# A change to a kernel

A Trainium2 kernel in Tile for eight cores. Each change is traced through the code before it is run; then its result is given, and at the end why.

## The inputs

From the reference program:

~~~python
D_MODEL = 1024
BATCH = 1
SEQ = 1024
DEPTH = 1
GDN_HEADS = 4
GDN_HEAD_DIM = 128
GDN_WIDTH = GDN_HEADS * GDN_HEAD_DIM
GDN_CONV = 4
GDN_CHUNK = 64
DIL_HEADS = 8
DIL_HEAD_DIM = 64
DIL_WIDTH = DIL_HEADS * DIL_HEAD_DIM
DIL_PATTERNS = ((128, 1), (512, 4), (2048, 16))
BAND_BLOCK = 128
MIX_WIDTH = GDN_WIDTH + DIL_WIDTH
IN_COLS = 3 * GDN_WIDTH + GDN_WIDTH + 2 * GDN_HEADS + 3 * DIL_WIDTH
D_FF = 2816
FFN_CONV = 3
EPS = 1e-6
kernel_name = "hymba_gdn_dilated_convffn"
_drawn_inputs = setup_float32
def setup_float32(seed: int = 0) -> dict:
    key = jax.random.key(0)
    ks = jax.random.split(key, 14)
    f32 = jnp.float32
    x = jax.random.normal(ks[0], (BATCH, SEQ, D_MODEL), f32)
    norm1_w = 1.0 + 0.02 * jax.random.normal(ks[1], (DEPTH, D_MODEL), f32)
    w_in = jax.random.normal(ks[2], (DEPTH, D_MODEL, IN_COLS), f32) * D_MODEL ** -0.5
    conv_qkv_w = jax.random.normal(ks[3], (DEPTH, GDN_CONV, 3 * GDN_WIDTH), f32) * GDN_CONV ** -0.5
    a_log = jnp.log(jax.random.uniform(ks[4], (DEPTH, GDN_HEADS), f32, 1.0, 16.0))
    dt = jnp.exp(jax.random.uniform(ks[5], (DEPTH, GDN_HEADS), f32, math.log(1e-3), math.log(1e-1)))
    dt_bias = dt + jnp.log(-jnp.expm1(-dt))
    gdn_norm_w = 1.0 + 0.02 * jax.random.normal(ks[6], (DEPTH, GDN_HEAD_DIM), f32)
    w_out = jax.random.normal(ks[7], (DEPTH, MIX_WIDTH, D_MODEL), f32) * MIX_WIDTH ** -0.5
    norm2_w = 1.0 + 0.02 * jax.random.normal(ks[8], (DEPTH, D_MODEL), f32)
    w_up = jax.random.normal(ks[9], (DEPTH, D_MODEL, 2 * D_FF), f32) * D_MODEL ** -0.5
    ffn_conv_w = jax.random.normal(ks[10], (DEPTH, FFN_CONV, 2 * D_FF), f32) * FFN_CONV ** -0.5
    w_down = jax.random.normal(ks[11], (DEPTH, D_FF, D_MODEL), f32) * D_FF ** -0.5
    final_norm_w = 1.0 + 0.02 * jax.random.normal(ks[12], (D_MODEL,), f32)
    return {"x": x, "norm1_w": norm1_w, "w_in": w_in, "conv_qkv_w": conv_qkv_w,
            "a_log": a_log, "dt_bias": dt_bias, "gdn_norm_w": gdn_norm_w, "w_out": w_out,
            "norm2_w": norm2_w, "w_up": w_up, "ffn_conv_w": ffn_conv_w, "w_down": w_down,
            "final_norm_w": final_norm_w}
def setup_float32(seed=0):
    import zlib
    import numpy as np
    out = dict(_drawn_inputs(seed))
    spreads = {}
    factors = {'norm1_w': 3.633, 'gdn_norm_w': 6.476, 'norm2_w': 12.03, 'final_norm_w': 8.342}
    for name, (base, spread) in spreads.items():
        noise = np.random.default_rng([zlib.crc32(name.encode()), seed]).standard_normal(out[name].shape)
        drawn = base * np.exp(spread * noise) if base else spread * noise
        out[name] = __import__('jax').numpy.asarray(drawn.astype(out[name].dtype))
    for name, factor in factors.items():
        out[name] = (out[name] * factor).astype(out[name].dtype)
    return out
def setup_inputs():
    return {k: jnp.asarray(v).astype(jnp.bfloat16) for k, v in setup_float32(0).items()}
~~~

## The kernel

This version passes the check below.

~~~python
import numpy as np
import ml_dtypes
from concourse import bass, mybir
from concourse.kernels.custom_comms.mesh import tile_mesh_allgather_device, tile_mesh_alltoall_device
BF = mybir.dt.bfloat16
F32 = mybir.dt.float32
ACT = mybir.ActivationFunctionType
OP = mybir.AluOpType
GROUPS = [list(range(8))]
NC1 = 5
def input_shard_spec():
    return {}
def _consts():
    p = np.arange(128)[:, None]
    f = np.arange(128)[None, :]
    ident = (p == f).astype(np.float32)
    ones = np.ones((128, 128), np.float32)
    levels = []
    for e in range(7):
        s = 1 << e
        levels.append(((p // (2 * s) == f // (2 * s)) & ((p // s) % 2 == 0) & ((f // s) % 2 == 1)).astype(np.float32))
    def strip_block(d, transposed):
        q, k = (f, p) if transposed else (p, f)
        dist = 128 * d + q - k
        c = (dist <= 128).astype(np.float32) + ((dist % 4 == 0) & (dist <= 512)) + (dist % 16 == 0)
        c = np.where(dist >= 0, c, 0)
        return np.where(c > 0, np.log(np.maximum(c, 1)), -1e30).astype(np.float32)
    s1 = np.concatenate([strip_block(d, False) for d in range(7, -1, -1)], 1)
    s2 = np.concatenate([strip_block(d, True) for d in range(8)], 1)
    small = np.concatenate([ident, ones, -ident], 1).astype(ml_dtypes.bfloat16)
    lev = np.concatenate(levels, 1).astype(ml_dtypes.bfloat16)
    strips = np.concatenate([s1, s2], 1).astype(ml_dtypes.bfloat16)
    tri = (f >= p).astype(np.float32)
    dec = np.where(f >= p, 0.0, -1e30).astype(np.float32)
    f32c = np.concatenate([tri, dec], 1).astype(np.float32)
    flags = np.zeros((8, 128, 4), np.float32)
    for c in range(8):
        flags[c, :, 0] = c % 2
        flags[c, :, 1] = 1 - c % 2
    return small, lev, strips, f32c, flags
def kernel(tc, ins, outs):
    nc = tc.nc
    V, A, G, T, SP = nc.vector, nc.scalar, nc.gpsimd, nc.tensor, nc.sync
    pid = nc.partition_id()
    h = pid // 2
    half = pid % 2
    c_small, c_lev, c_strips, c_f32, c_flags = _consts()
    d_small = nc.inline_tensor(c_small, name="c_small")
    d_lev = nc.inline_tensor(c_lev, name="c_lev")
    d_strips = nc.inline_tensor(c_strips, name="c_strips")
    d_f32 = nc.inline_tensor(c_f32, name="c_f32")
    d_flags = nc.inline_tensor(c_flags, name="c_flags")
    x = ins["x"][0]
    w_in = ins["w_in"][0].rearrange("(k p) f -> p k f", p=128)
    P = tc.alloc_tile_pool(name="persist", bufs=1, side="left")
    wo = P.tile([128, 8, 1024], BF, name="wo")
    wu1 = P.tile([128, 8, 2, NC1 * 256], BF, name="wu1")
    cs = P.tile([128, 384], BF, name="cs")
    ident, ones, nident = cs[:, 0:128], cs[:, 128:256], cs[:, 256:384]
    xres = P.tile([128, 8, 130], BF, name="xres")
    fw = P.tile([128, 1024], BF, name="fw")
    prm = P.tile([128, 32], F32, name="prm")
    fcw = P.tile([128, 3, 44], F32, name="fcw")
    eps = P.tile([128, 2], F32, name="eps")
    recv = P.tile([128, 8, 260], BF, name="recv")
    V.memset(eps[:, 0:1], 1e-6)
    V.memset(eps[:, 1:2], -0.5 * float(np.log(128.0)))
    Q = tc.alloc_tile_pool(name="ph1b", bufs=1, side="left")
    Z = tc.alloc_tile_pool(name="ph1a", bufs=1, side="right")
    PS = tc.alloc_tile_pool(name="ps", bufs=1, space=bass.MemoryType.PSUM)
    def bank(name, dt=F32, tag="b"):
        return PS.tile([128, 512 if dt == F32 else 1024], dt, name=name, tag=tag, bufs={"b": 5, "d": 2, "n": 1}[tag])
    def dbank(name, dt=F32):
        return bank(name, dt, "d")
    def nbank(name, dt=F32):
        return bank(name, dt, "n")
    def after(a, b):
        dep = mybir.DependencyInfo(mybir.DependencyClass.NoSync, mybir.DependencyReason.SCHED_ONLY)
        tc.add_manual_dep(a.ins, b.ins.name, dep, reason="table order")
        return a
    xT = Z.tile([128, 8, 1040], BF, name="xT")
    W = Z.tile([128, 4, 8, 128], BF, name="W")
    Wd = Z.tile([128, 8, 3, 64], BF, name="Wd")
    Wba = Z.tile([128, 8, 8], BF, name="Wba")
    raw1 = Z.tile([16, 128], BF, name="raw1")
    raw2 = Z.tile([13, 128], BF, name="raw2")
    rawf = Z.tile([44, 3, 128], BF, name="rawf")
    flg = Q.tile([128, 4], F32, name="flg")
    lev = Q.tile([128, 7, 128], BF, name="lev")
    strips = Q.tile([128, 2, 1024], BF, name="strips")
    f32c = Q.tile([128, 2, 128], F32, name="f32c")
    tri, dec = f32c[:, 0, :], f32c[:, 1, :]
    ab = Z.tile([128, 2], BF, name="ab")
    onef = Z.tile([1, 4], F32, name="onef")
    for k in range(8):
        SP.dma_start(out=xT[:, k, 16:1040], in_=x[:, k * 128 : (k + 1) * 128], transpose=True)
    A.dma_start(out=raw1[0:8, :], in_=ins["norm1_w"][0].rearrange("(a b) -> a b", b=128))
    A.dma_start(out=cs[:], in_=d_small[:, :])
    for s in (1, 0, 2, 3):
        A.dma_start(out=W[:, s, :, :], in_=w_in[:, :, bass.ds(h * 128 + s * 512, 128)])
    nle = A.preload_act_table_set("natural_log_exp_and_others")
    G.dma_start(out=raw1[8:16, :], in_=ins["norm2_w"][0].rearrange("(a b) -> a b", b=128))
    G.dma_start(out=Wba[:], in_=w_in[:, :, 2048:2056])
    for s in range(3):
        G.dma_start(out=raw2[4 * s : 4 + 4 * s, :], in_=ins["conv_qkv_w"][0][:, bass.ds(h * 128 + s * 512, 128)])
    G.dma_start(out=raw2[12:13, :], in_=ins["gdn_norm_w"][:, :])
    G.dma_start(out=flg[:], in_=d_flags[bass.ds(pid, 1), :, :].rearrange("o p f -> (o p) f"))
    G.dma_start(out=ab[:, 0:1], in_=ins["a_log"][:, bass.ds(h, 1)].to_broadcast([128, 1]))
    G.dma_start(out=ab[:, 1:2], in_=ins["dt_bias"][:, bass.ds(h, 1)].to_broadcast([128, 1]))
    pay = Q.tile([128, 9, 260], BF, name="pay")
    G.memset(pay[:], 0.0)
    V.memset(xT[:, :, 0:16], 0.0)
    V.memset(onef[:], 1.0)
    for s in range(3):
        SP.dma_start(out=Wd[:, :, s, :], in_=w_in[:, :, bass.ds(2056 + s * 512 + pid * 64, 64)])
    SP.dma_start(out=f32c[:], in_=d_f32[:, :].rearrange("p (a b) -> p a b", a=2))
    SP.dma_start(out=lev[:], in_=d_lev[:, :].rearrange("p (a b) -> p a b", a=7))
    SP.dma_start(out=strips[:], in_=d_strips[:, :].rearrange("p (a b) -> p a b", a=2))
    SP.dma_start(out=rawf[:], in_=ins["ffn_conv_w"][0].rearrange("t (f p) -> f t p", p=128))
    prev = []
    def bulk(out, in_):
        d = SP.dma_start(out=out, in_=in_)
        prev.append(d)
        if len(prev) > 2:
            dep = mybir.DependencyInfo(mybir.DependencyClass.Sync, mybir.DependencyReason.DATA)
            tc.add_manual_dep(d.ins, prev[-3].ins.name, dep, reason="two weight loads in flight")
    wo_src = ins["w_out"][0].rearrange("(k p) f -> p k f", p=128)
    for c in range(4):
        bulk(wo[:, 2 * c : 2 * c + 2, :], wo_src[:, 2 * c : 2 * c + 2, :])
    wu_src = ins["w_up"][0].rearrange("(k p) f -> p k f", p=128)
    for c in range(NC1):
        for o in range(2):
            bulk(wu1[:, :, o, c * 256 : (c + 1) * 256], wu_src[:, :, o * 2816 + c * 256 : o * 2816 + (c + 1) * 256])
    n1, n2 = prm[:, 0:8], prm[:, 8:16]
    wz = Z.tile([128, 512], BF, name="wz")
    V.memset(wz[:], 0.0)
    dm = nbank("dm")
    for i in range(14):
        T.matmul(dm[:], wz[:, 0:128], wz[:], start=True, stop=True)
    tp = dbank("tp_prm", BF)
    T.transpose(tp[:, 0:16], raw1[:, :], ident[0:16, 0:16])
    V.tensor_copy(prm[:, 0:16], tp[:, 0:16])
    dg = Z.tile([128, 12, 128], BF, name="dg")
    xg = Z.tile([128, 8, 512], BF, name="xg")
    xh = Z.tile([128, 8, 4], BF, name="xh")
    Ws = Z.tile([128, 8, 192], BF, name="Ws")
    pg = [bank(f"pg{i}") for i in range(4)]
    pba = bank("pba")
    SS = [None, None]
    oth = 1 - half
    for k in range(8):
        V.tensor_scalar(xg[:, k, :], xT[:, k, bass.ds(half * 512 + 16, 512)], n1[:, k : k + 1], None, OP.mult)
        V.tensor_scalar(xh[:, k, 0:3], xT[:, k, 525:528], n1[:, k : k + 1], None, OP.mult)
        for o in range(2):
            sq = Z.tile([128, 512], BF, name=f"sq{o}", bufs=4)
            A.activation(sq[:], xT[:, k, bass.ds((half if o == 0 else oth) * 512 + 16, 512)], ACT.Square)
            if k == 0:
                SS[o] = sq
            else:
                S2 = Z.tile([128, 512], BF, name=f"S{o}", bufs=2)
                V.tensor_tensor(S2[:], SS[o][:], sq[:], OP.add)
                SS[o] = S2
        for i in (1, 0, 2, 3):
            T.matmul(pg[i][:], W[:, i, k, :], xg[:, k, :], start=(k == 0), stop=(k == 7))
        for n in range(4):
            T.matmul(
                pba[:, 8 * n : 8 * n + 8], xg[:, k, n * 128 : (n + 1) * 128], Wba[:, k, :],
                start=(k == 0 and n == 0), stop=(k == 7), skip_group_check=True,
            )
        for i in range(3):
            T.matmul(
                pba[:, 32 + 4 * i : 35 + 4 * i], W[:, i, k, :], xh[:, k, 0:3],
                start=False, stop=(k == 7), skip_group_check=True,
            )
        if k == 3:
            tp2 = dbank("tp_prm2", BF)
            T.transpose(tp2[:, 0:13], raw2[:, :], ident[0:13, 0:13])
            V.tensor_copy(prm[:, 16:29], tp2[:, 0:13])
            for i in range(12):
                V.tensor_scalar(dg[:, i, :], ident, prm[:, 16 + i : 17 + i], None, OP.mult)
    G.tensor_copy(xres[:], xT[:, :, bass.ds(pid * 128 + 14, 130)])
    psr = dbank("psr")
    for n in range(4):
        T.matmul(psr[:, n : n + 1], SS[0][:, n * 128 : (n + 1) * 128], ones[:, 0:1], start=True, stop=True)
    T.matmul(psr[:, 4:7], ones, SS[1][:, 509:512], start=True, stop=True)
    psg = dbank("psg")
    T.matmul(psg[:], ones, SS[0][:], start=True, stop=True)
    lnr = Z.tile([128, 8], F32, name="lnr")
    rsr = Z.tile([128, 8], F32, name="rsr")
    A.activation(lnr[:, 0:7], psr[:, 0:7], ACT.Ln, bias=eps[:, 0:1], scale=1.0 / 1024)
    A.activation(rsr[:, 0:7], lnr[:, 0:7], ACT.Exp, scale=-0.5)
    rs_own, rs_h = rsr[:, 0:4], rsr[:, 4:7]
    lnt = Q.tile([128, 512], F32, name="lnt", tag="f", bufs=3)
    rs_g = Z.tile([128, 512], F32, name="rs_g")
    A.activation(lnt[:], psg[:], ACT.Ln, bias=eps[:, 0:1], scale=1.0 / 1024)
    A.activation(rs_g[:], lnt[:], ACT.Exp, scale=-0.5)
    sm = Q.tile([128, 80], F32, name="sm")
    abf, ea = sm[:, 0:2], sm[:, 2:3]
    u, ba = sm[:, 8:16], sm[:, 16:24]
    g, gcs, kes, ge, gam, sh = (sm[:, 24 + 4 * i : 28 + 4 * i] for i in range(6))
    V.tensor_copy(abf, ab[:])
    A.activation(ea, abf[:, 0:1], ACT.Exp)
    V.tensor_copy(sm[:, 48:80], pba[:, 0:32])
    bav = sm[:, 48:80].rearrange("p (n c) -> p n c", n=4)
    V.tensor_tensor(ba[:, 0:4], bav[:, :, bass.ds(h, 1)].rearrange("p n o -> p (n o)"), rs_own, OP.mult)
    V.tensor_tensor(ba[:, 4:8], bav[:, :, bass.ds(h + 4, 1)].rearrange("p n o -> p (n o)"), rs_own, OP.mult)
    V.tensor_scalar(ba[:, 4:8], ba[:, 4:8], abf[:, 1:2], None, OP.add)
    V.tensor_scalar(u[:, 0:4], ba[:, 0:4], -1.0, 80.0, OP.mult, OP.min)
    V.scalar_tensor_tensor(u[:, 4:8], ba[:, 4:8], -1.0, ba[:, 4:8], OP.mult, OP.min)
    A.activation(u, u, ACT.Exp)
    lnu = A.activation(u, u, ACT.Ln, bias=1.0)
    silu_set = after(A.preload_act_table_set("silu_and_others"), lnu)
    V.scalar_tensor_tensor(g, ba[:, 4:8], 0.0, u[:, 4:8], OP.max, OP.add)
    V.tensor_scalar(g, g, ea, -1.0, OP.mult, OP.mult)
    gw = Z.tile([128, 4, 128], F32, name="gw")
    cin = Z.tile([128, 3, 515], BF, name="cin")
    act3 = Q.tile([128, 3, 512], BF, name="act3")
    silus = []
    for i in (1, 0, 2):
        V.scalar_tensor_tensor(cin[:, i, 0:3], pba[:, 32 + 4 * i : 35 + 4 * i], flg[:, 0:1], rs_h, OP.mult, OP.mult)
        V.tensor_tensor(cin[:, i, 3:515], pg[i][:], rs_g[:], OP.mult)
        if i == 1:
            V.tensor_copy(gw[:], g.unsqueeze(2).to_broadcast([128, 4, 128]))
        pc = bank("pc")
        for t in range(4):
            conv_last = T.matmul(pc[:], dg[:, 4 * i + t, :], cin[:, i, t : t + 512], start=(t == 0), stop=(t == 3))
        silus.append(after(A.activation(act3[:, i, :], pc[:], ACT.Silu), silu_set))
    zt = Z.tile([128, 512], BF, name="zt")
    V.tensor_tensor(zt[:], pg[3][:], rs_g[:], OP.mult)
    szw = Q.tile([128, 512], BF, name="szw")
    silus.append(after(A.activation(szw[:], zt[:], ACT.Silu), silu_set))
    nle = A.preload_act_table_set("natural_log_exp_and_others")
    for q in silus:
        after(nle, q)
    pgc = bank("pgc")
    T.matmul(pgc[:, 0:4], tri, g, start=True, stop=True)
    pgb = bank("pgb")
    for n in range(4):
        T.matmul(pgb[:, n * 128 : (n + 1) * 128], gw[:, n, :], tri, start=True, stop=True)
    V.tensor_copy(gcs, pgc[:, 0:4])
    V.tensor_tensor(sh, gcs, u[:, 0:4], OP.add)
    E = Q.tile([128, 4, 128], F32, name="E")
    for n in range(4):
        V.scalar_tensor_tensor(E[:, n, :], pgb[:, n * 128 : (n + 1) * 128], sh[:, n : n + 1], dec, OP.subtract, OP.add)
    pgl = pgb[:].rearrange("p (n t) -> p n t", n=4)[:, :, 127]
    V.tensor_tensor(kes, pgl, sh, OP.subtract)
    kq = Q.tile([128, 4, 2, 128], BF, name="kq")
    for j, i in ((0, 1), (1, 0)):
        sqk = Q.tile([128, 512], BF, name="sqk", tag="h", bufs=5)
        V.tensor_tensor(sqk[:], act3[:, i, :], act3[:, i, :], OP.mult)
        pss = bank("pss")
        T.matmul(pss[:], ones, sqk[:], start=True, stop=True)
        l2 = Q.tile([128, 512], F32, name="l2", tag="f", bufs=3)
        after(A.activation(l2[:], pss[:], ACT.Ln, bias=eps[:, 0:1]), nle)
        r2 = Q.tile([128, 512], BF, name="r2", tag="h", bufs=5)
        if j == 0:
            A.activation(r2[:], l2[:], ACT.Exp, scale=-0.5)
        else:
            A.activation(r2[:], l2[:], ACT.Exp, scale=-0.5, bias=eps[:, 1:2])
        V.tensor_tensor(kq[:, :, j, :], act3[:, i, :].rearrange("p (n t) -> p n t", n=4), r2[:].rearrange("p (n t) -> p n t", n=4), OP.mult)
    after(A.activation(E[:], E[:], ACT.Exp), nle)
    after(A.activation(kes, kes, ACT.Exp), nle)
    after(A.activation(ge, pgl, ACT.Exp), nle)
    after(A.activation(gam, gcs, ACT.Exp), nle)
    gam_bc = Q.tile([128, 512], BF, name="gam_bc")
    after(A.activation(gam_bc[:], pgb[:], ACT.Exp), nle)
    LT = Q.tile([128, 4, 2, 128], BF, name="LT")
    for m in range(2):
        pk = bank("pk")
        for i in range(2):
            n = 2 * m + i
            T.matmul(pk[:, i * 256 : (i + 1) * 256], kq[:, n, 0, :], kq[:, n, :, :].rearrange("p a b -> p (a b)"), start=True, stop=True)
        V.tensor_tensor(
            LT[:, 2 * m : 2 * m + 2, :, :], pk[:].rearrange("p (n a b) -> p n a b", n=2, a=2),
            E[:, 2 * m : 2 * m + 2, :].unsqueeze(2).to_broadcast([128, 2, 2, 128]), OP.mult,
        )
    XX = [None, None]
    CT = []
    PX = []
    for s in range(7):
        CT.append(Q.tile([128, 4, 128], BF, name=f"ct{s}"))
    for m in range(2):
        V.tensor_tensor(CT[0][:, 2 * m : 2 * m + 2, :], LT[:, 2 * m : 2 * m + 2, 0, :], lev[:, 0, :].unsqueeze(1).to_broadcast([128, 2, 128]), OP.mult)
    for s in range(1, 7):
        (V if s < 3 else G).tensor_tensor(CT[s][:], LT[:, :, 0, :], lev[:, s, :].unsqueeze(1).to_broadcast([128, 4, 128]), OP.mult)
    def evac_x(m, px, s):
        xx = Q.tile([128, 2, 2, 128], BF, name=f"xx{s}_{m}", tag=f"xx{m}", bufs=2)
        if s < 6:
            A.activation(xx[:, 0, :, :], px[:, 0:256].rearrange("p (a b) -> p a b", a=2), ACT.Copy)
        V.tensor_copy(xx[:, 1, :, :], px[:, 256:512].rearrange("p (a b) -> p a b", a=2))
        XX[m] = xx
    for m in range(2):
        px = bank("px")
        PX.append(px)
        for i in range(2):
            n = 2 * m + i
            sl, st = slice(i * 128, (i + 1) * 128), slice(256 + i * 128, 384 + i * 128)
            T.matmul(px[:, sl], ident, ident, start=(i == 0), stop=False, skip_group_check=True)
            T.matmul(px[:, sl], CT[0][:, n, :], nident, start=False, stop=True, skip_group_check=True)
            T.matmul(px[:, st], ident, ident, start=False, stop=False, skip_group_check=True)
            T.matmul(px[:, st], nident, CT[0][:, n, :], start=False, stop=True, skip_group_check=True)
        evac_x(m, px, 0)
    for s in range(1, 7):
        for m in range(2):
            xx = XX[m]
            pt = bank("pt")
            for i in range(2):
                T.matmul(pt[:, i * 128 : (i + 1) * 128], CT[s][:, 2 * m + i, :], xx[:, 0, i, :], start=True, stop=True)
            ts = Q.tile([128, 2, 128], BF, name=f"ts{m}", bufs=2)
            ptv = pt[:, 0:256].rearrange("p (a b) -> p a b", a=2)
            if m == 0:
                A.activation(ts[:], ptv, ACT.Copy, scale=-1.0)
            else:
                V.tensor_scalar(ts[:], ptv, -1.0, None, OP.mult)
            px = PX[m]
            for i in range(2):
                if s < 6:
                    T.matmul(px[:, i * 128 : (i + 1) * 128], xx[:, 1, i, :], ts[:, i, :], start=False, stop=True, skip_group_check=True)
            for i in range(2):
                T.matmul(px[:, 256 + i * 128 : 256 + (i + 1) * 128], ts[:, i, :], xx[:, 1, i, :], start=False, stop=True, skip_group_check=True)
            evac_x(m, px, s)
    rhs = Q.tile([128, 4, 2, 128], BF, name="rhs")
    ke = Q.tile([128, 4, 128], BF, name="ke")
    ptk = bank("ptk", BF)
    ptv = bank("ptv", BF)
    for n in range(4):
        T.transpose(ptk[:, n * 128 : (n + 1) * 128], kq[:, n, 0, :], ident)
        T.transpose(ptv[:, n * 128 : (n + 1) * 128], act3[:, 2, n * 128 : (n + 1) * 128], ident)
    A.activation(rhs[:, :, 0, :], ptv[:, 0:512].rearrange("p (n d) -> p n d", n=4), ACT.Copy)
    for n in range(4):
        A.activation(rhs[:, n, 1, :], ptk[:, n * 128 : (n + 1) * 128], ACT.Copy, scale=gam[:, n : n + 1])
        V.tensor_scalar(ke[:, n, :], ptk[:, n * 128 : (n + 1) * 128], kes[:, n : n + 1], None, OP.mult)
    qd = Q.tile([128, 4, 128], BF, name="qd")
    V.tensor_tensor(qd[:], kq[:, :, 1, :], gam_bc[:].rearrange("p (n t) -> p n t", n=4), OP.mult)
    V.tensor_scalar(szw[:], szw[:], prm[:, 28:29], None, OP.mult)
    VW = Q.tile([128, 4, 2, 128], BF, name="VW")
    AT = Q.tile([128, 4, 128], BF, name="AT")
    QT = Q.tile([128, 4, 128], BF, name="QT")
    for m in range(2):
        pv = bank("pv")
        for i in range(2):
            n = 2 * m + i
            T.matmul(pv[:, i * 256 : (i + 1) * 256], XX[m][:, 1, i, :], rhs[:, n, :, :].rearrange("p a b -> p (a b)"), start=True, stop=True)
        if m == 0:
            A.activation(VW[:, 0:2, :, :].rearrange("p n a b -> p (n a b)"), pv[:], ACT.Copy)
        else:
            V.tensor_copy(VW[:, 2:4, :, :].rearrange("p n a b -> p (n a b)"), pv[:])
    pa = bank("pa")
    pq = bank("pq")
    for n in range(4):
        T.matmul(pa[:, n * 128 : (n + 1) * 128], VW[:, n, 1, :], ke[:, n, :], start=True, stop=True)
        V.scalar_tensor_tensor(AT[:, n, :], ident, ge[:, n : n + 1], pa[:, n * 128 : (n + 1) * 128], OP.mult, OP.subtract)
    for n in range(4):
        T.matmul(pq[:, n * 128 : (n + 1) * 128], VW[:, n, 1, :], LT[:, n, 1, :], start=True, stop=True)
    V.tensor_tensor(QT[:], qd[:], pq[:].rearrange("p (n t) -> p n t", n=4), OP.subtract)
    SPn = []
    for n in range(4):
        pst = bank("pst")
        T.matmul(pst[:, 0:128], ke[:, n, :], VW[:, n, 0, :], start=True, stop=(n == 0))
        if n > 0:
            T.matmul(pst[:, 0:128], AT[:, n, :], SPn[-1][:, 0:128], start=False, stop=True)
        if n < 3:
            T.matmul(pst[:, 128:256], AT[:, n, :], ident if n == 0 else SPn[-1][:, 128:256], start=True, stop=True)
        st = Q.tile([128, 256], BF, name=f"st{n}")
        V.tensor_copy(st[:, 0:128], pst[:, 0:128])
        if n < 3:
            A.activation(st[:, 128:256], pst[:, 128:256], ACT.Copy)
        SPn.append(st)
    Sall = Q.tile([128, 8, 128], BF, name="Sall")
    tile_mesh_allgather_device(tc, Sall[:], SPn[3][:, 0:128], "R p f -> S p R f", replica_groups=GROUPS)
    po = bank("po")
    for n in range(4):
        T.matmul(po[:, n * 128 : (n + 1) * 128], VW[:, n, 0, :], LT[:, n, 1, :], start=(n == 0), stop=False, skip_group_check=True)
    for n in range(1, 4):
        T.matmul(po[:, n * 128 : (n + 1) * 128], SPn[n - 1][:, 0:128], QT[:, n, :], start=False, stop=False, skip_group_check=True)
    pqp = bank("pqp")
    QP = Q.tile([128, 4, 128], BF, name="QP")
    for n in range(1, 4):
        T.matmul(pqp[:, n * 128 : (n + 1) * 128], SPn[n - 1][:, 128:256], QT[:, n, :], start=True, stop=True)
    V.tensor_copy(QP[:, 0, :], QT[:, 0, :])
    A.activation(QP[:, 1:4, :], pqp[:, 128:512].rearrange("p (n t) -> p n t", n=3), ACT.Copy)
    Sin = Q.tile([128, 128], BF, name="Sin")
    V.tensor_scalar(Sin[:], Sall[:, bass.ds(h * 2, 1), :].rearrange("p o f -> p (o f)"), flg[:, 0:1], None, OP.mult)
    T.matmul(po[:], Sin[:], QP[:].rearrange("p n t -> p (n t)"), start=False, stop=True, skip_group_check=True)
    osq = Q.tile([128, 512], BF, name="osq", tag="h", bufs=5)
    A.activation(osq[:], po[:], ACT.Square)
    o1 = Q.tile([128, 512], BF, name="o1", tag="h", bufs=5)
    V.tensor_tensor(o1[:], po[:], szw[:], OP.mult)
    pos = bank("pos")
    T.matmul(pos[:], ones, osq[:], start=True, stop=True)
    ol = Q.tile([128, 512], F32, name="ol", tag="f", bufs=3)
    orr = Q.tile([128, 512], BF, name="orr", tag="h", bufs=5)
    A.activation(ol[:], pos[:], ACT.Ln, bias=eps[:, 0:1], scale=1.0 / 128)
    A.activation(orr[:], ol[:], ACT.Exp, scale=-0.5)
    o1v = o1[:].rearrange("p (n t) -> p n t", n=4)
    orv = orr[:].rearrange("p (n t) -> p n t", n=4)
    V.tensor_tensor(pay[:, bass.ds(half * 4, 4), 2:130], o1v, orv, OP.mult)
    V.tensor_tensor(pay[:, bass.ds(half * 4 + 1, 4), 0:2], o1v[:, :, 126:128], orv[:, :, 126:128], OP.mult)
    for k in range(8):
        V.tensor_scalar(Ws[:, k, :], Wd[:, k, :, :].rearrange("p a b -> p (a b)"), n1[:, k : k + 1], None, OP.mult)
    rs_bc = Z.tile([128, 1024], F32, name="rs_bc")
    rs_row = Z.tile([128, 8], F32, name="rs_row")
    pso = dbank("pso")
    T.matmul(pso[:], ones, SS[1][:], start=True, stop=True)
    lno = Q.tile([128, 512], F32, name="lno", tag="f", bufs=3)
    after(A.activation(lno[:], pso[:], ACT.Ln, bias=eps[:, 0:1], scale=1.0 / 1024), nle)
    A.activation(rs_bc[:, bass.ds(oth * 512, 512)], lno[:], ACT.Exp, scale=-0.5)
    G.tensor_copy(rs_bc[:, bass.ds(half * 512, 512)], rs_g[:])
    psq = dbank("psq")
    for n in range(4):
        T.matmul(psq[:, n : n + 1], SS[1][:, n * 128 : (n + 1) * 128], ones[:, 0:1], start=True, stop=True)
    lnq = Z.tile([128, 4], F32, name="lnq")
    after(A.activation(lnq[:], psq[:, 0:4], ACT.Ln, bias=eps[:, 0:1], scale=1.0 / 1024), nle)
    A.activation(rs_row[:, bass.ds(oth * 4, 4)], lnq[:], ACT.Exp, scale=-0.5)
    V.tensor_copy(rs_row[:, bass.ds(half * 4, 4)], rs_own)
    pd = [dbank(f"pd{i}") for i in range(2)]
    for i in range(2):
        for k in range(8):
            T.matmul(pd[i][:], Ws[:, k, 0:128], xT[:, k, 16 + i * 512 : 528 + i * 512], start=(k == 0), stop=(k == 7))
    qa = Q.tile([65, 1024], BF, name="qa")
    ka = Q.tile([65, 1024], BF, name="ka")
    V.memset(ka[64:65, :], 1.0)
    for i in range(2):
        sl = slice(i * 512, (i + 1) * 512)
        V.scalar_tensor_tensor(qa[0:64, sl], pd[i][0:64, :], 0.125, rs_bc[0:64, sl], OP.mult, OP.mult)
        V.tensor_tensor(ka[0:64, sl], pd[i][64:128, :], rs_bc[64:128, sl], OP.mult)
    va = Q.tile([128, 8, 128], BF, name="va")
    V.memset(va[:, :, 64:128], 1.0)
    pvv = nbank("pvv")
    for i in range(8):
        for k in range(8):
            T.matmul(pvv[:, i * 64 : (i + 1) * 64], xT[:, k, 16 + i * 128 : 144 + i * 128], Ws[:, k, 128:192], start=(k == 0), stop=(k == 7))
    for i in range(8):
        A.activation(va[:, i, 0:64], pvv[:, i * 64 : (i + 1) * 64], ACT.Copy, scale=rs_row[:, i : i + 1])
    tpf = dbank("tp_fcw", BF)
    for t in range(3):
        T.transpose(tpf[:, t * 64 : t * 64 + 44], rawf[:, t, :], ident[0:44, 0:44])
    V.tensor_copy(fcw[:], tpf[:, 0:192].rearrange("p (t f) -> p t f", t=3)[:, :, 0:44])
    Z.release()
    U = tc.alloc_tile_pool(name="wu2", bufs=1, side="right")
    wu2 = U.tile([128, 8, 2, 2816 - NC1 * 256], BF, name="wu2")
    for c in range(NC1, 11):
        for o in range(2):
            lo = (c - NC1) * 256
            bulk(wu2[:, :, o, lo : lo + 256], wu_src[:, :, o * 2816 + c * 256 : o * 2816 + (c + 1) * 256])
    wd1 = U.tile([128, 12, 1024], BF, name="wd1")
    wd_src = ins["w_down"][0].rearrange("(f p) c -> p f c", p=128)
    for c in range(6):
        bulk(wd1[:, 2 * c : 2 * c + 2, :], wd_src[:, 2 * c : 2 * c + 2, :])
    bulk(fw[:], ins["final_norm_w"][:].unsqueeze(0).to_broadcast([128, 1024]))
    def wup(k, o, f):
        if f < 2 * NC1:
            return wu1[:, k, o, f * 128 : (f + 1) * 128]
        return wu2[:, k, o, (f - 2 * NC1) * 128 : (f - 2 * NC1 + 1) * 128]
    mx = Q.tile([128, 8, 2], F32, name="mx")
    mb = Q.tile([128, 8], BF, name="mb")
    for i in range(8):
        L = (i + 1) * 128
        nb = 0
        for c0 in range(0, L, 512):
            w = min(512, L - c0)
            ps = dbank("s1")
            T.matmul(ps[:, 0:w], ident, strips[:, 0, 1024 - L + c0 : 1024 - L + c0 + w], start=True, stop=False)
            T.matmul(ps[:, 0:w], qa[0:64, i * 128 : (i + 1) * 128], ka[0:64, c0 : c0 + w], start=False, stop=True)
            V.reduce_max(mx[:, i, nb : nb + 1], ps[:, 0:w], axis=mybir.AxisListType.X)
            nb += 1
        if nb == 1:
            V.tensor_scalar(mb[:, i : i + 1], mx[:, i, 0:1], -1.0, None, OP.mult)
        else:
            V.scalar_tensor_tensor(mb[:, i : i + 1], mx[:, i, 0:1], mx[:, i, 1:2], mx[:, i, 0:1], OP.max, OP.max)
            V.tensor_scalar(mb[:, i : i + 1], mb[:, i : i + 1], -1.0, None, OP.mult)
    for i in range(2):
        pm = nbank("pm")
        for j in range(4):
            n = 4 * i + j
            T.matmul(pm[0:1, j * 128 : (j + 1) * 128], mb[:, n : n + 1], ident, start=True, stop=True)
        V.tensor_copy(qa[64:65, i * 512 : (i + 1) * 512], pm[0:1, :])
    for gq in range(2):
        pn = nbank("pn")
        nk = 4 * (gq + 1)
        for j in range(nk):
            q0 = max(j * 128, gq * 512)
            w = (gq + 1) * 512 - q0
            d0 = q0 - j * 128
            ps = dbank("s2")
            T.matmul(ps[:, 0:w], ident, strips[:, 1, d0 : d0 + w], start=True, stop=False)
            T.matmul(ps[:, 0:w], ka[:, j * 128 : (j + 1) * 128], qa[:, q0 : q0 + w], start=False, stop=True)
            pT = Q.tile([128, 512], BF, name="pT", bufs=3)
            after(A.activation(pT[:, 0:w], ps[:, 0:w], ACT.Exp), nle)
            T.matmul(pn[:, 512 - w : 512], va[:, j, :], pT[:, 0:w], start=(j == 0), stop=(j == nk - 1), skip_group_check=True)
        rl = Q.tile([128, 512], F32, name="rl", tag="f", bufs=3)[0:64, :]
        rd = Q.tile([128, 512], F32, name="rd", tag="f", bufs=3)[0:64, :]
        A.activation(rl, pn[64:128, :], ACT.Ln)
        A.activation(rd, rl, ACT.Exp, scale=-1.0)
        pnv = pn[0:64, :].rearrange("p (n t) -> p n t", n=4)
        rdv = rd.rearrange("p (n t) -> p n t", n=4)
        V.tensor_tensor(pay[0:64, 4 * gq : 4 * gq + 4, 132:260], pnv, rdv, OP.mult)
        V.tensor_tensor(pay[0:64, 4 * gq + 1 : 4 * gq + 5, 130:132], pnv[:, :, 126:128], rdv[:, :, 126:128], OP.mult)
    dm2 = dbank("dm2")
    for i in range(14):
        T.matmul(dm2[:, 0:390], ident, pay[:, 0:3, 130:260], start=True, stop=True)
    tile_mesh_alltoall_device(tc, recv[:], pay[:, 0:8, :], replica_groups=GROUPS)
    PS.release()
    Q.release()
    Q = tc.alloc_tile_pool(name="ph2", bufs=1, side="left")
    PS = tc.alloc_tile_pool(name="ps2", bufs=6, space=bass.MemoryType.PSUM)
    PO = tc.alloc_tile_pool(name="ps3", bufs=1, space=bass.MemoryType.PSUM)
    def bank(name, dt=F32):
        return PS.tile([128, 512 if dt == F32 else 1024], dt, name=name, tag="b")
    wd2 = Q.tile([128, 10, 1024], BF, name="wd2")
    for c in range(5):
        bulk(wd2[:, 2 * c : 2 * c + 2, :], wd_src[:, 12 + 2 * c : 14 + 2 * c, :])
    mix = Q.tile([128, 4, 260], BF, name="mix")
    rv = recv[:].rearrange("p (a b) f -> p a b f", b=2)
    V.tensor_tensor(mix[:, :, 0:130], rv[:, :, 0, 0:130], rv[:, :, 1, 0:130], OP.add)
    A.activation(mix[0:64, :, 130:260], rv[0:64, :, 0, 130:260], ACT.Copy)
    V.tensor_copy(mix[64:128, :, 130:260], rv[0:64, :, 1, 130:260])
    x1 = Q.tile([128, 8, 130], F32, name="x1")
    x1b = Q.tile([128, 8, 128], BF, name="x1b")
    x1n = Q.tile([128, 8, 130], BF, name="x1n")
    sq2 = Q.tile([128, 8, 130], BF, name="sq2")
    h2 = Q.tile([128, 8, 130], BF, name="h2")
    pss = PO.tile([128, 512], F32, name="pss")
    for g0 in range(0, 8, 3):
        ng = min(3, 8 - g0)
        ps = bank("pw")
        for j in range(ng):
            m = g0 + j
            for c in range(8):
                r = mix[:, c, 0:130] if c < 4 else mix[:, c - 4, 130:260]
                T.matmul(ps[:, j * 130 : (j + 1) * 130], wo[:, c, m * 128 : (m + 1) * 128], r, start=(c == 0), stop=(c == 7))
        V.tensor_tensor(x1[:, g0 : g0 + ng, :], ps[:, 0 : ng * 130].rearrange("p (a b) -> p a b", a=ng), xres[:, g0 : g0 + ng, :], OP.add)
        A.activation(sq2[:, g0 : g0 + ng, :], x1[:, g0 : g0 + ng, :], ACT.Square)
        V.tensor_tensor(x1n[:, g0 : g0 + ng, :], x1[:, g0 : g0 + ng, :], n2[:, g0 : g0 + ng].unsqueeze(2).to_broadcast([128, ng, 130]), OP.mult)
        for j in range(ng):
            T.matmul(pss[:, 0:130], ones, sq2[:, g0 + j, :], start=(g0 + j == 0), stop=(g0 + j == 7))
    G.tensor_copy(x1b[:], x1[:, :, 2:130])
    l2 = Q.tile([128, 130], F32, name="l2")
    r2 = Q.tile([128, 130], BF, name="r2")
    A.activation(l2[:], pss[:, 0:130], ACT.Ln, bias=eps[:, 0:1], scale=1.0 / 1024)
    r2e = A.activation(r2[:], l2[:], ACT.Exp, scale=-0.5)
    silu2 = after(A.preload_act_table_set("silu_and_others"), r2e)
    V.tensor_tensor(h2[:], x1n[:], r2[:].unsqueeze(1).to_broadcast([128, 8, 130]), OP.mult)
    po = [PO.tile([128, 512], F32, name="pss" if i == 0 else "po1") for i in range(2)]
    for i in range(2):
        for j in range(4):
            T.matmul(po[i][:, j * 128 : (j + 1) * 128], x1b[:, 4 * i + j, :], ident, start=(j == 0), stop=False, skip_group_check=True)
    at = Q.tile([128, 22, 128], BF, name="at")
    for g0 in range(0, 22, 3):
        ng = min(3, 22 - g0)
        res = []
        for half2 in range(2):
            ps = bank("pu")
            for j in range(ng):
                f = half2 * 22 + g0 + j
                for k in range(8):
                    T.matmul(ps[:, j * 130 : (j + 1) * 130], wup(k, half2, g0 + j), h2[:, k, :], start=(k == 0), stop=(k == 7))
            cv = Q.tile([128, 3, 128], F32, name=f"cv{half2}", bufs=2)
            for j in range(ng):
                f = half2 * 22 + g0 + j
                b = j * 130
                A.activation(cv[:, j, :], ps[:, b + 2 : b + 130], ACT.Copy, scale=fcw[:, 2, f : f + 1])
                V.scalar_tensor_tensor(cv[:, j, :], ps[:, b + 1 : b + 129], fcw[:, 1, f : f + 1], cv[:, j, :], OP.mult, OP.add)
                V.scalar_tensor_tensor(cv[:, j, :], ps[:, b : b + 128], fcw[:, 0, f : f + 1], cv[:, j, :], OP.mult, OP.add)
            res.append(cv)
        sg = Q.tile([128, 3, 128], F32, name="sg", bufs=2)
        last_silu = after(A.activation(sg[:, 0:ng, :], res[0][:, 0:ng, :], ACT.Silu), silu2)
        (G if ng == 3 else V).tensor_tensor(at[:, g0 : g0 + ng, :], sg[:, 0:ng, :], res[1][:, 0:ng, :], OP.mult)
        for f in range(max(0, g0 - 3), 22 if ng < 3 else g0):
            for i in range(2):
                T.matmul(po[i][:], at[:, f, :], (wd1[:, f, i * 512 : (i + 1) * 512] if f < 12 else wd2[:, f - 12, i * 512 : (i + 1) * 512]), start=False, stop=(f == 21), skip_group_check=True)
    fss = Q.tile([128, 4], F32, name="fss")
    junk = Q.tile([128, 512], BF, name="junk", bufs=2)
    nle2 = after(A.preload_act_table_set("natural_log_exp_and_others"), last_silu)
    for i in range(2):
        junk = Q.tile([128, 512], BF, name="junk", bufs=2)
        A.activation(junk[:], po[i][:], ACT.Square, accum_out=fss[:, i : i + 1])
    V.tensor_tensor(fss[:, 2:3], fss[:, 0:1], fss[:, 1:2], OP.add)
    A.activation(fss[:, 3:4], fss[:, 2:3], ACT.Ln, bias=eps[:, 0:1], scale=1.0 / 1024)
    A.activation(fss[:, 3:4], fss[:, 3:4], ACT.Exp, scale=-0.5)
    fin = Q.tile([128, 1024], BF, name="fin")
    every = Q.tile([128, 8, 1024], BF, name="every")
    for i in range(2):
        V.scalar_tensor_tensor(fin[:, i * 512 : (i + 1) * 512], po[i][:], fss[:, 3:4], fw[:, i * 512 : (i + 1) * 512], OP.mult, OP.mult)
    tile_mesh_allgather_device(tc, every[:], fin[:], "R p f -> S p R f", replica_groups=GROUPS)
    SP.dma_start(out=outs[0][0].rearrange("(r p) f -> p r f", p=128), in_=every[:])
    PO.release()
    PS.release()
    Q.release()
    U.release()
    P.release()
~~~

## The check

Each version is built for the chip and then run in the instruction-level simulator with its race detector on. The run must end, and the outputs must be finite and agree with the reference within bounds. A version can fail by a data race, a semaphore race, a deadlock, NaN or inf, wrong values, a read of memory that it has not written, or a refusal by the build. The simulator fills memory that was never written with NaN and refuses most reads of bytes that still belong to an earlier tile. Tile gives a tile its slot at its first write; tiles of one tag take their slots in the order in which the code first writes them, while other ready work may be reordered; a deadlock over slots is found when the kernel is built.

## Change 1, to the kernel above

~~~diff
--- before.py
+++ after.py
@@ -135,8 +135,8 @@
     wz = Z.tile([128, 512], BF, name="wz")
     V.memset(wz[:], 0.0)
     dm = nbank("dm")
-    for i in range(14):
-        T.matmul(dm[:], wz[:, 0:128], wz[:], start=True, stop=True)
+    for i in range(34):
+        T.matmul(dm[:, 0:256], wz[:, 0:128], wz[:, 0:256], start=True, stop=True)
     tp = dbank("tp_prm", BF)
     T.transpose(tp[:, 0:16], raw1[:, :], ident[0:16, 0:16])
     V.tensor_copy(prm[:, 0:16], tp[:, 0:16])
@@ -147,10 +147,13 @@
     pg = [bank(f"pg{i}") for i in range(4)]
     pba = bank("pba")
     SS = [None, None]
+    sadds = {}
     oth = 1 - half
     for k in range(8):
-        V.tensor_scalar(xg[:, k, :], xT[:, k, bass.ds(half * 512 + 16, 512)], n1[:, k : k + 1], None, OP.mult)
+        xgi = V.tensor_scalar(xg[:, k, :], xT[:, k, bass.ds(half * 512 + 16, 512)], n1[:, k : k + 1], None, OP.mult)
         V.tensor_scalar(xh[:, k, 0:3], xT[:, k, 525:528], n1[:, k : k + 1], None, OP.mult)
+        if k >= 3:
+            after(xgi, sadds[k - 2])
         for o in range(2):
             sq = Z.tile([128, 512], BF, name=f"sq{o}", bufs=4)
             A.activation(sq[:], xT[:, k, bass.ds((half if o == 0 else oth) * 512 + 16, 512)], ACT.Square)
@@ -158,7 +161,7 @@
                 SS[o] = sq
             else:
                 S2 = Z.tile([128, 512], BF, name=f"S{o}", bufs=2)
-                V.tensor_tensor(S2[:], SS[o][:], sq[:], OP.add)
+                sadds[k] = V.tensor_tensor(S2[:], SS[o][:], sq[:], OP.add)
                 SS[o] = S2
         for i in (1, 0, 2, 3):
             T.matmul(pg[i][:], W[:, i, k, :], xg[:, k, :], start=(k == 0), stop=(k == 7))
@@ -172,14 +175,14 @@
                 pba[:, 32 + 4 * i : 35 + 4 * i], W[:, i, k, :], xh[:, k, 0:3],
                 start=False, stop=(k == 7), skip_group_check=True,
             )
-        if k == 3:
+        if k == 5:
             tp2 = dbank("tp_prm2", BF)
             T.transpose(tp2[:, 0:13], raw2[:, :], ident[0:13, 0:13])
             V.tensor_copy(prm[:, 16:29], tp2[:, 0:13])
             for i in range(12):
                 V.tensor_scalar(dg[:, i, :], ident, prm[:, 16 + i : 17 + i], None, OP.mult)
     G.tensor_copy(xres[:], xT[:, :, bass.ds(pid * 128 + 14, 130)])
-    psr = dbank("psr")
+    psr = nbank("psr")
     for n in range(4):
         T.matmul(psr[:, n : n + 1], SS[0][:, n * 128 : (n + 1) * 128], ones[:, 0:1], start=True, stop=True)
     T.matmul(psr[:, 4:7], ones, SS[1][:, 509:512], start=True, stop=True)
@@ -213,6 +216,12 @@
     V.scalar_tensor_tensor(g, ba[:, 4:8], 0.0, u[:, 4:8], OP.max, OP.add)
     V.tensor_scalar(g, g, ea, -1.0, OP.mult, OP.mult)
     gw = Z.tile([128, 4, 128], F32, name="gw")
+    for k in range(8):
+        V.tensor_scalar(Ws[:, k, :], Wd[:, k, :, :].rearrange("p a b -> p (a b)"), n1[:, k : k + 1], None, OP.mult)
+    pd = [dbank(f"pd{i}") for i in range(2)]
+    for i in range(2):
+        for k in range(8):
+            T.matmul(pd[i][:], Ws[:, k, 0:128], xT[:, k, 16 + i * 512 : 528 + i * 512], start=(k == 0), stop=(k == 7))
     cin = Z.tile([128, 3, 515], BF, name="cin")
     act3 = Q.tile([128, 3, 512], BF, name="act3")
     silus = []
@@ -239,15 +248,10 @@
         T.matmul(pgb[:, n * 128 : (n + 1) * 128], gw[:, n, :], tri, start=True, stop=True)
     V.tensor_copy(gcs, pgc[:, 0:4])
     V.tensor_tensor(sh, gcs, u[:, 0:4], OP.add)
-    E = Q.tile([128, 4, 128], F32, name="E")
-    for n in range(4):
-        V.scalar_tensor_tensor(E[:, n, :], pgb[:, n * 128 : (n + 1) * 128], sh[:, n : n + 1], dec, OP.subtract, OP.add)
-    pgl = pgb[:].rearrange("p (n t) -> p n t", n=4)[:, :, 127]
-    V.tensor_tensor(kes, pgl, sh, OP.subtract)
     kq = Q.tile([128, 4, 2, 128], BF, name="kq")
     for j, i in ((0, 1), (1, 0)):
         sqk = Q.tile([128, 512], BF, name="sqk", tag="h", bufs=5)
-        V.tensor_tensor(sqk[:], act3[:, i, :], act3[:, i, :], OP.mult)
+        sqi = V.tensor_tensor(sqk[:], act3[:, i, :], act3[:, i, :], OP.mult)
         pss = bank("pss")
         T.matmul(pss[:], ones, sqk[:], start=True, stop=True)
         l2 = Q.tile([128, 512], F32, name="l2", tag="f", bufs=3)
@@ -256,14 +260,54 @@
         if j == 0:
             A.activation(r2[:], l2[:], ACT.Exp, scale=-0.5)
         else:
-            A.activation(r2[:], l2[:], ACT.Exp, scale=-0.5, bias=eps[:, 1:2])
+            r2i = A.activation(r2[:], l2[:], ACT.Exp, scale=-0.5, bias=eps[:, 1:2])
         V.tensor_tensor(kq[:, :, j, :], act3[:, i, :].rearrange("p (n t) -> p n t", n=4), r2[:].rearrange("p (n t) -> p n t", n=4), OP.mult)
-    after(A.activation(E[:], E[:], ACT.Exp), nle)
-    after(A.activation(kes, kes, ACT.Exp), nle)
-    after(A.activation(ge, pgl, ACT.Exp), nle)
-    after(A.activation(gam, gcs, ACT.Exp), nle)
+    E = Q.tile([128, 4, 128], F32, name="E")
+    for n in range(4):
+        es = V.scalar_tensor_tensor(E[:, n, :], pgb[:, n * 128 : (n + 1) * 128], sh[:, n : n + 1], dec, OP.subtract, OP.add)
+        after(es, sqi)
+    pgl = pgb[:].rearrange("p (n t) -> p n t", n=4)[:, :, 127]
+    V.tensor_tensor(kes, pgl, sh, OP.subtract)
+    after(A.activation(E[:], E[:], ACT.Exp), r2i)
+    after(A.activation(kes, kes, ACT.Exp), r2i)
+    after(A.activation(ge, pgl, ACT.Exp), r2i)
+    after(A.activation(gam, gcs, ACT.Exp), r2i)
     gam_bc = Q.tile([128, 512], BF, name="gam_bc")
-    after(A.activation(gam_bc[:], pgb[:], ACT.Exp), nle)
+    after(A.activation(gam_bc[:], pgb[:], ACT.Exp), r2i)
+    rs_bc = Z.tile([128, 1024], F32, name="rs_bc")
+    rs_row = Z.tile([128, 8], F32, name="rs_row")
+    pso = nbank("pso")
+    T.matmul(pso[:], ones, SS[1][:], start=True, stop=True)
+    lno = Q.tile([128, 512], F32, name="lno", tag="f", bufs=3)
+    after(A.activation(lno[:], pso[:], ACT.Ln, bias=eps[:, 0:1], scale=1.0 / 1024), r2i)
+    A.activation(rs_bc[:, bass.ds(oth * 512, 512)], lno[:], ACT.Exp, scale=-0.5)
+    A.activation(rs_bc[:, bass.ds(half * 512, 512)], rs_g[:], ACT.Copy)
+    psq = nbank("psq")
+    for n in range(4):
+        T.matmul(psq[:, n : n + 1], SS[1][:, n * 128 : (n + 1) * 128], ones[:, 0:1], start=True, stop=True)
+    lnq = Z.tile([128, 4], F32, name="lnq")
+    after(A.activation(lnq[:], psq[:, 0:4], ACT.Ln, bias=eps[:, 0:1], scale=1.0 / 1024), r2i)
+    A.activation(rs_row[:, bass.ds(oth * 4, 4)], lnq[:], ACT.Exp, scale=-0.5)
+    V.tensor_copy(rs_row[:, bass.ds(half * 4, 4)], rs_own)
+    qa = Q.tile([65, 1024], BF, name="qa")
+    ka = Q.tile([65, 1024], BF, name="ka")
+    V.memset(ka[64:65, :], 1.0)
+    for i in range(2):
+        sl = slice(i * 512, (i + 1) * 512)
+        V.scalar_tensor_tensor(qa[0:64, sl], pd[i][0:64, :], 0.125, rs_bc[0:64, sl], OP.mult, OP.mult)
+        V.tensor_tensor(ka[0:64, sl], pd[i][64:128, :], rs_bc[64:128, sl], OP.mult)
+    va = Q.tile([128, 8, 128], BF, name="va")
+    V.memset(va[:, :, 64:128], 1.0)
+    pvv = nbank("pvv")
+    for i in range(8):
+        for k in range(8):
+            T.matmul(pvv[:, i * 64 : (i + 1) * 64], xT[:, k, 16 + i * 128 : 144 + i * 128], Ws[:, k, 128:192], start=(k == 0), stop=(k == 7))
+    for i in range(8):
+        A.activation(va[:, i, 0:64], pvv[:, i * 64 : (i + 1) * 64], ACT.Copy, scale=rs_row[:, i : i + 1])
+    tpf = dbank("tp_fcw", BF)
+    for t in range(3):
+        T.transpose(tpf[:, t * 64 : t * 64 + 44], rawf[:, t, :], ident[0:44, 0:44])
+    V.tensor_copy(fcw[:], tpf[:, 0:192].rearrange("p (t f) -> p t f", t=3)[:, :, 0:44])
     LT = Q.tile([128, 4, 2, 128], BF, name="LT")
     for m in range(2):
         pk = bank("pk")
@@ -396,46 +440,6 @@
     orv = orr[:].rearrange("p (n t) -> p n t", n=4)
     V.tensor_tensor(pay[:, bass.ds(half * 4, 4), 2:130], o1v, orv, OP.mult)
     V.tensor_tensor(pay[:, bass.ds(half * 4 + 1, 4), 0:2], o1v[:, :, 126:128], orv[:, :, 126:128], OP.mult)
-    for k in range(8):
-        V.tensor_scalar(Ws[:, k, :], Wd[:, k, :, :].rearrange("p a b -> p (a b)"), n1[:, k : k + 1], None, OP.mult)
-    rs_bc = Z.tile([128, 1024], F32, name="rs_bc")
-    rs_row = Z.tile([128, 8], F32, name="rs_row")
-    pso = dbank("pso")
-    T.matmul(pso[:], ones, SS[1][:], start=True, stop=True)
-    lno = Q.tile([128, 512], F32, name="lno", tag="f", bufs=3)
-    after(A.activation(lno[:], pso[:], ACT.Ln, bias=eps[:, 0:1], scale=1.0 / 1024), nle)
-    A.activation(rs_bc[:, bass.ds(oth * 512, 512)], lno[:], ACT.Exp, scale=-0.5)
-    G.tensor_copy(rs_bc[:, bass.ds(half * 512, 512)], rs_g[:])
-    psq = dbank("psq")
-    for n in range(4):
-        T.matmul(psq[:, n : n + 1], SS[1][:, n * 128 : (n + 1) * 128], ones[:, 0:1], start=True, stop=True)
-    lnq = Z.tile([128, 4], F32, name="lnq")
-    after(A.activation(lnq[:], psq[:, 0:4], ACT.Ln, bias=eps[:, 0:1], scale=1.0 / 1024), nle)
-    A.activation(rs_row[:, bass.ds(oth * 4, 4)], lnq[:], ACT.Exp, scale=-0.5)
-    V.tensor_copy(rs_row[:, bass.ds(half * 4, 4)], rs_own)
-    pd = [dbank(f"pd{i}") for i in range(2)]
-    for i in range(2):
-        for k in range(8):
-            T.matmul(pd[i][:], Ws[:, k, 0:128], xT[:, k, 16 + i * 512 : 528 + i * 512], start=(k == 0), stop=(k == 7))
-    qa = Q.tile([65, 1024], BF, name="qa")
-    ka = Q.tile([65, 1024], BF, name="ka")
-    V.memset(ka[64:65, :], 1.0)
-    for i in range(2):
-        sl = slice(i * 512, (i + 1) * 512)
-        V.scalar_tensor_tensor(qa[0:64, sl], pd[i][0:64, :], 0.125, rs_bc[0:64, sl], OP.mult, OP.mult)
-        V.tensor_tensor(ka[0:64, sl], pd[i][64:128, :], rs_bc[64:128, sl], OP.mult)
-    va = Q.tile([128, 8, 128], BF, name="va")
-    V.memset(va[:, :, 64:128], 1.0)
-    pvv = nbank("pvv")
-    for i in range(8):
-        for k in range(8):
-            T.matmul(pvv[:, i * 64 : (i + 1) * 64], xT[:, k, 16 + i * 128 : 144 + i * 128], Ws[:, k, 128:192], start=(k == 0), stop=(k == 7))
-    for i in range(8):
-        A.activation(va[:, i, 0:64], pvv[:, i * 64 : (i + 1) * 64], ACT.Copy, scale=rs_row[:, i : i + 1])
-    tpf = dbank("tp_fcw", BF)
-    for t in range(3):
-        T.transpose(tpf[:, t * 64 : t * 64 + 44], rawf[:, t, :], ident[0:44, 0:44])
-    V.tensor_copy(fcw[:], tpf[:, 0:192].rearrange("p (t f) -> p t f", t=3)[:, :, 0:44])
     Z.release()
     U = tc.alloc_tile_pool(name="wu2", bufs=1, side="right")
     wu2 = U.tile([128, 8, 2, 2816 - NC1 * 256], BF, name="wu2")
~~~

### Trace

1. Hunks in order.
 - a) `dm`: 34 matmuls into `dm[:, 0:256]`, where there were 14 into the full bank (tag n).
 - b) New dict `sadds`; `after(xgi, sadds[k - 2])` for k >= 3.
 - c) `tp_prm2` and the `dg` build move from k == 3 to k == 5 (tag d).
 - d) `psr` goes from tag d to tag n.
 - e) The `Ws` scaling and the `pd0`/`pd1` projections move ahead of the convolutions (tag d).
 - f) The `E`/`kes` block moves after the `kq` loop; `es` is ordered after `sqi`, and the exps after `r2i`.
 - g) `rs_bc`, `rs_row`, `qa`, `ka`, `va` and `fcw` move up. `pso` and `psq` take tag n, and the half-copy of `rs_bc` moves from GpSimd to ScalarE.
 - h) The old copies of these lines are deleted.

2. Hunk a. `wz[:, 0:256]` is written by `V.memset(wz[:], 0.0)`. The output is 256 fp32, or 1024 bytes, inside one 2 KiB bank. Each matmul has start and stop, and `dm` has no reader, so narrowing it leaves no unwritten columns to be read. Its slot is released after matmul 34.

3. Hunk b: does each key exist, and does the edge point forwards? In `bulk`, `add_manual_dep(d.ins, prev[-3].ins.name)` makes the later instruction depend on the earlier, so `after(a, b)` puts a behind b.
 - k=0 takes the `SS[o] = sq` branch and stores nothing.
 - k=1 stores the o=1 add as `sadds[1]`.
 - k=3 uses `sadds[1]`, k=5 uses `sadds[3]`, k=7 uses `sadds[5]`. All exist.
 - The add at k=1 needs only squares of `xT`, never `xg[3]`. No cycle.
 - Both ends are VectorE, so an edge without a semaphore is an ordering on one queue. No data passes over it.

 The square tiles have four slots per `o` and the sums two. Sum k reads sum k-1 and frees it afterwards, so neither tag blocks.

4. Hunk c. `dg` is first read in the convolution, after the k loop. `prm[:, 28:29]` is read much later by the `szw` scaling. `prm[:, 0:16]`, read at k=0, still comes from `tp_prm`. A transpose output of 13 bf16 columns has an odd count; the Trainium skill's PSUM page says the half-word after it is zeroed, and column 13 of `tp2` is not read. That closes.

5. Tag d, two slots. First writes in code order: `tp_prm`, `tp_prm2`, `psg`, `pd0`, `pd1`, `tp_fcw`, then the `s1` tiles.
 - `tp_prm` is freed by the copy into `prm[:, 0:16]`, `tp_prm2` by the copy into `prm[:, 16:29]`, `psg` by the `lnt` Ln.
 - `pd0` and `pd1` then hold both slots until the `qa`/`ka` writes.

 Can anything needed for those writes want a d slot in between? They need `rs_bc`, which needs `rs_g` (from `psg`, already done) and `lno` (from `pso`). `pso = nbank("pso")` is off tag d, so the question closes on that line. With `pso` still on d there would have been a cycle. `tp_fcw` is first written after `pd`.

6. Tag n, one slot. Order: `dm`, `psr`, `pso`, `psq`, `pvv`, then `pm` and `pn`.
 - `psr` columns 0 to 6 are written by five matmuls and read as `psr[:, 0:7]` by the Ln, then freed.
 - `pso` is freed by the `lno` Ln, which is ordered after `r2i`.
 - `psq` is freed by `lnq`, also after `r2i`.
 - `pvv` is freed by the eight `va` copies, which need `rs_row`, complete once `lnq` and the `rs_own` copy are done.

 Each release depends only on earlier tiles, provided `r2i` does not need a later tile of tag n. `r2i` needs `l2`, `pss` (tag b) and `act3`; none needs a tag n tile later than `psr`. `psr` is freed before the gate values, hence before `silu_set`. No cycle.

7. Tag b, five slots: `pg0` to `pg3`, `pba`, three `pc`, `pgc`, `pgb`, two `pss`, then `pk`. The exps of `ge` and `gam_bc`, which read `pgb`, now come after `r2i`, so `pgb` is held longer. At the second `pss` the possible holders are `pgb`, `pgc`, the first `pss` and the `pc` of i = 2 until its silu has read it, while `pg0`, `pg1`, `pg2` are freed by `cin`, `pg3` by `zt`, `pba` by the `sm` copy and the halo products. `pgc` is freed by the `gcs` copy. `es` waits on `sqi`, which reads `act3[:, 0, :]` and writes `sqk`, and needs neither `pgb` nor `E`. So `pgb` is freed eventually and `pk` finds a slot.

8. Tag f, three slots: now `lnt`, `l2`, `l2`, `lno`, `ol`, `rl`, `rd`. `lno` takes the slot of `lnt`, freed by the `rs_g` exp, or one freed by an `r2` exp. `ol` comes later and finds freed slots. Tag h keeps its order.

9. Names and reads in the moved block.
 - `r2i` is bound in the j=1 trip, before any use, and `sqi` is last bound in that trip. `pgl` is defined before `kes` and `ge` use it.
 - `Ws` is written once, by reading `Wd` and `n1`. `Wd` comes from three SP transfers, s = 0 to 2, covering all 192 columns.
 - `SS[1]` is final after k=7.
 - `rs_bc`: columns at `oth * 512` from Exp, at `half * 512` from the ScalarE copy, together all 1024. `rs_row`: four from Exp and four from `rs_own`.
 - `sl` is rebound later inside the `px` loop before use.
 - `qa[64:65]` is still written after `s1` and before `s2`.

10. The new operand: `A.activation(rs_bc[...], rs_g[:], ACT.Copy)`. Both are fp32 in SBUF with 128 partitions and 512 columns, and ScalarE already writes `rs_bc` at a register offset. The ScalarE page of the Trainium skill says copy is in every table set, so it is right wherever it lands. Removing the GpSimd copy removes no explicit wait; dependencies are derived from tile accesses.

11. Tables. Could a Ln or Exp slip under the silu set? `lno`, `lnq` and the four exps sit after `r2i`, which follows its `l2` Ln, which is `after(..., nle)`; `nle` follows every silu. The `rs_bc` and `rs_row` exps read `lno` and `lnq`. All ends are ScalarE.

12. Bank sharing. `pd` accumulates per tile in its own bank. The `pvv` groups run one after another with disjoint columns; a later start clears bits only of finished groups. VectorE reads `pgb` for `es` and `kes` while ScalarE reads it for `ge` and `gam_bc`; these share a tile, so same-bank accesses by two engines are serialised.

13. Space. No tile is added or enlarged; `Z.release()` stays in place, behind readers that only moved earlier.

14. Weighing. No fault appeared. The riskiest new arrangement is `pd0`/`pd1` holding both d slots across the convolutions and norms, closed by `pso = nbank("pso")` and by `r2i` needing no d or n slot after those of `psg` and `psr`. The forecast is that the version builds, runs to the end and agrees with the reference; the remaining doubt is a slot-order interaction in the scheduler.

Verdict before the run: it passes the check (chance of passing: 88 in 100).

### Result

The version passed the check.

## Why change 1 passed

A near version deadlocked:

~~~text
concourse.bass_interp.DeadlockException: Deadlock detected!
Tile pso_546 (needed by I-547, InstMatmult from kernel.py::280) is waiting for a slot of tag 'd' of pool 'ps' (bufs=2); all of that tag's slots are held by pd0_454, pd1_455.
If the tiles on a line above must be live at the same time, raise bufs= for their tag or give some of them another tag.
Core 0, ins I-549, InstActivation from kernel.py::282 deadlocked waiting for instruction I-547, InstMatmult from kernel.py::280 to complete in instruction I-549
Core 0, ins I-550, InstActivation from kernel.py::283 deadlocked waiting for instruction I-549, InstActivation from kernel.py::282 to complete in instruction I-550
[cut]
~~~

From that version to this one:

~~~diff
--- before.py
+++ after.py
@@ -277,5 +277,5 @@
     rs_bc = Z.tile([128, 1024], F32, name="rs_bc")
     rs_row = Z.tile([128, 8], F32, name="rs_row")
-    pso = dbank("pso")
+    pso = nbank("pso")
     T.matmul(pso[:], ones, SS[1][:], start=True, stop=True)
     lno = Q.tile([128, 512], F32, name="lno", tag="f", bufs=3)
@@ -283,5 +283,5 @@
     A.activation(rs_bc[:, bass.ds(oth * 512, 512)], lno[:], ACT.Exp, scale=-0.5)
     A.activation(rs_bc[:, bass.ds(half * 512, 512)], rs_g[:], ACT.Copy)
-    psq = dbank("psq")
+    psq = nbank("psq")
     for n in range(4):
         T.matmul(psq[:, n : n + 1], SS[1][:, n * 128 : (n + 1) * 128], ones[:, 0:1], start=True, stop=True)
~~~

The weakest point is tag d, which has two slots (`"d": 2`). The change moves `pd = [dbank(f"pd{i}") for i in range(2)]` ahead of the convolutions, so `pd0` and `pd1` hold both slots until the `qa` and `ka` writes have read them. Those writes also read `rs_bc`. Half of `rs_bc` comes from `lno`, and `lno` reads `pso`.

In the near version `pso` was still a `dbank`. Its matmul I-547 waited for a d slot; the message names the holders, `pd0_454` and `pd1_455`. The `lno` activation I-549 waited on I-547, and the `rs_bc` exp I-550 waited on I-549. That the `qa` and `ka` reads close the ring follows from the code, since the message is cut.

`pso = nbank("pso")` breaks the ring. Tag n's one slot is free once the Ln has read `psr`, and nothing on that path needs `pd0` or `pd1`. The rule comes from code and message: a tile whose result frees a tag's holders must not need a slot of that tag while they hold all of its slots.

In the kernel before the change, `pso` also used tag d, but its tile was written and read before `pd0` and `pd1` in code order, so it had its slot before they filled the tag, although their release still depended on its result.

On a chip. No chip run of this version is shown, and a pass in the simulator leaves that open.

The trace in hindsight. Step 5 decided it: `pd0` and `pd1` hold both d slots, and it named the cycle that `pso` on d would make. Step 6 supplied the other half, that tag n frees without them.

Two slips, neither reaching the outcome. Step 11, "the four exps": five are ordered after `r2i`, for `E`, `kes`, `ge`, `gam` and `gam_bc`. Step 13, "readers that only moved earlier": the transpose of `raw2`, a Z tile, moved later, from `k == 3` to `k == 5`, yet still precedes `Z.release()`.

The pass settles step 14's doubt about slot order in the scheduler, for this build. No step rested on left-out lines.

To carry over. When PSUM tiles are moved earlier so that they live longer, list every tile their consumers still need and check that none of these must take a slot of the same tag while the moved tiles fill it.
